# A change to a kernel

A Trainium2 kernel in raw Bass. Each change is traced through the code before it is run; then its result is given, and at the end why.

## The inputs

From the reference program:

~~~python
D_MODEL = 1024
BATCH = 1
SEQ = 256
DEPTH = 2
CONV_WIDTH = D_MODEL // 2
CONV_HEADS = 8
CONV_K = 3
POOL_WIDTH = D_MODEL // 2
POOL_WINDOWS = (2, 4, 8, 16)
POOL_GROUPS = len(POOL_WINDOWS)
POOL_GROUP_DIM = POOL_WIDTH // POOL_GROUPS
MIX_WIDTH = CONV_WIDTH + POOL_WIDTH
IN_COLS = 4 * CONV_WIDTH + 2 * POOL_WIDTH
NORM_EPS = 1e-6
N_MIXERS = 4
HEAD_DIM = 64
Q_BLOCK = 128
D_FF = 2816
EPS = 1e-6
NEG = -1e30
FORCE = 1e9
NSA_HQ = 16
NSA_HKV = 4
CMP_BLOCK = 32
CMP_STRIDE = 16
CMP_HIDDEN = 256
SEL_BLOCK = 64
SEL_TOPK = 16
NSA_WINDOW = 512
NSA_IN = NSA_HQ * HEAD_DIM + 6 * NSA_HKV * HEAD_DIM + 3 * NSA_HQ
DIFF_H = 8
DIFF_IN = 3 * DIFF_H * 2 * HEAD_DIM
GDN_H = 8
GDN_DK = 128
GDN_DV = 128
GDN_CONV = 4
GDN_CHUNK = 64
GDN_QKV = GDN_H * (2 * GDN_DK + GDN_DV)
GDN_IN = GDN_QKV + 2 * GDN_H + GDN_H * GDN_DV
SWA_HQ = 16
SWA_HKV = 4
SWA_WINDOW = 128
SWA_IN = (SWA_HQ + 2 * SWA_HKV) * HEAD_DIM
f32 = jnp.float32
_drawn_inputs = setup_inputs
def setup_inputs(seed=0):
    out = dict(first_inputs(seed))
    for name, value in second_inputs(seed + 1).items():
        if name != "x":
            out[name + "_2"] = value
    return out
def setup_inputs(seed=0):
    import zlib
    import numpy as np
    out = dict(_drawn_inputs(seed))
    spreads = {}
    factors = {'g_post': 2.785,
     'ffn1_norm_2': 5.364,
     'mix_norm_2': 3.338,
     'ffn2_norm_2': 6.351,
     'nsa_q_norm_2': 8.0,
     'nsa_k_norm_2': 8.0,
     'nsa_cmp_pos_2': 8.0,
     'diff_q_norm_2': 5.885,
     'diff_k_norm_2': 7.162,
     'diff_subln_2': 7.621}
    for name, (base, spread) in spreads.items():
        noise = np.random.default_rng([zlib.crc32(name.encode()), seed]).standard_normal(out[name].shape)
        drawn = base * np.exp(spread * noise) if base else spread * noise
        out[name] = __import__('jax').numpy.asarray(drawn.astype(out[name].dtype))
    for name, factor in factors.items():
        out[name] = (out[name] * factor).astype(out[name].dtype)
    return out
~~~

## The kernel

This version passes the check below. Parts that the changes do not touch are left out, as marked.

~~~python
import math
from contextlib import ExitStack
import concourse.bass as bass
from concourse import mybir
from concourse.alu_op_type import AluOpType as ALU
F32 = mybir.dt.float32
F32R = mybir.dt.float32r
I32 = mybir.dt.int32
ACT = mybir.ActivationFunctionType
AX = mybir.AxisListType
P = 128
T = 256
TT = T // P
D = 1024
KD = D // P
EPS = 1e-6
NEG = -1e30
CW = 512
IN1 = 6 * CW
WINDOWS = (2, 4, 8, 16)
DFF = 2816
NPAIR = DFF // 256
DH = 64
HQ = 16
HKV = 4
G = HQ // HKV
CMP_HIDDEN = 256
CMP_TILES = 32 * DH // P
NCMP = T // 16 - 1
# ... lines 30 to 32 left out
LAM_INIT = 0.8 - 0.6 * math.exp(-0.3)
RAW = 3
SPL = 3
LEAD = SPL - 1
CH = 2048
CC = 256
A_GPRE, A_GPOST, A_F1, A_MIX, A_F2, A_POOL, A_CONV, A_N = 0, 16, 32, 48, 64, 80, 88, 112
B_BADA, B_POS, B_NQ, B_NK, B_DQ, B_DK, B_SUB, B_N = 0, 48, 80, 81, 84, 85, 86, 87
IN1_ORDER = [8, 9, 0, 1, 4, 5, 10, 11, 6, 7, 2, 3]
DIFF_ORDER = [0, 4, 1, 5, 8, 2, 6, 9, 3, 7, 10, 11]
# ... lines 43 to 48 stand in the diff
ENTRY_NSA, ENTRY_DIFF = 1, 4
OUT_BLK, OUT_NSA, OUT_DIFF = (0, 1), 3, 6
OUT_FFN = {0: 2, 1: 4, 2: 5, 3: 7}
class Tally:
    def __init__(self, sem):
        self.sem, self.n, self.it, self.per = sem, 0, None, 0
    def add(self, ins):
        ins.then_inc(self.sem, 1)
        self.n += 1
        return self.n
    def value(self, n):
        return n if self.it is None else n + self.it * self.per
# ... lines 61 to 71 stand in the diff
        if side:
            items.append(side.pop(0))
    items += [("w", "out1", 1, c) for c in OUT1_ORDER]
    def ffn(q):
        got = []
        for j in range(NPAIR):
            got += [("w", "fin", q, j, 0), ("w", "fin", q, j, 1)]
            if j:
                got.append(("w", "fout", q, j - 1))
        return got + [("w", "fout", q, NPAIR - 1)]
    items += ffn(0)
    items += [("w", "nsa", c) for c in NSA_ORDER[:10]]
    items += [("w", "cmp", 0, half) for half in range(2)]
    items += [("w", "nsa", NSA_ORDER[10])]
    items += [("w", "cmp", 1, half) for half in range(2)]
# ... lines 87 to 92 left out
def two_blocks_kernel(nc, a, out):
    ctx = ExitStack()
    with ctx:
        def sb(name, shape, dt=F32):
            return ctx.enter_context(nc.sbuf_tensor(name, shape, dt))
        def sem(name):
            return ctx.enter_context(nc.semaphore(name))
        x = sb("x", [P, TT, D])
        xn = sb("xn", [P, TT, D])
        proj = sb("proj", [P, 2 * 3072])
        pf = proj[:, :].rearrange("p (k t) -> p k t", t=T)
        raw = sb("raw", [P, RAW, CH])
# ... lines 105 to 107 left out
        hT_hi, hT_lo = hT[:, 0], hT[:, 1]
        sT_hi = sb("sT_hi", [P, KD, T], F32R)
        sT_lo = sb("sT_lo", [P, KD, T], F32R)
        bias = sb("bias", [P, HQ, T])
        wpool = bias[:, 0:4, :].rearrange("p (l g) n -> p l (g n)", l=2).rearrange("p l (g n) -> p l g n", g=4)
# ... lines 113 to 116 left out
        ident = sb("ident", [P, P])
        ones = sb("ones", [P, P])
        colA = sb("colA", [P, A_N])
        colB = sb("colB", [P, B_N])
        w2 = sb("w2", [P, 2, 2, DH])
        lam = sb("lam", [P, 4, DH])
        lam_s = sb("lam_s", [P, 8])
        count_fix = sb("count_fix", [P, 4, 16])
        pos1 = sb("pos1", [P, 16])
        cact = sb("cact", [P, KD])
# ... lines 127 to 129 left out
        gate_col = sb("gate_col", [P, KD])
        gq = sb("gq", [P, 2])
        gsub = sb("gsub", [P, 1])
# ... lines 133 to 137 left out
        nt0 = sb("nt0", [P, 64])
        nt1 = sb("nt1", [P, 64])
        nt2 = sb("nt2", [P, 64])
        scratch = sb("scratch", [P, 2048])
        region = sb("region", [P, 7 * 1024])
        acc_ada = region[:, 0:3072]
        diag = xn[:, 0, :]
# ... lines 145 to 155 stand in the diff
        rdiag = xn[:, 0, 0:T]
        rsB = xn[:, 1, 0:T]
        qT = region[:, 0:2048].rearrange("p (h t) -> p h t", t=T)
        kT = region[:, 2048:4096].rearrange("p (h t) -> p h t", t=T)
        sc = region[:, 4096:7168].rearrange("p (b n) -> p b n", b=3)
        pT = scratch.rearrange("p (b n) -> p b n", b=2)
        dsq = pT[:, :, 512:1024]
# ... lines 163 to 183 left out
        otmp = region[:, 6144:6656]
        wtmp = proj[:, wt0:wt0 + 512]
        whi_f, hT_hi_f, sT_hi_f, cmp_hi_f = (v.bitcast(F32) for v in (whi[:, :, :], hT_hi, sT_hi[:, :, :], cmp_hi))
        acc = ctx.enter_context(nc.psum_tensor("acc", [P, 8, 512], F32))
        raw_landed = [sem(f"raw_landed{i}") for i in range(RAW)]
        params_landed = sem("params_landed")
        x_landed = sem("x_landed")
        wsmall_landed = sem("wsmall_landed")
        out_stored = sem("out_stored")
        consts_ready = sem("consts_ready")
# ... lines 194 to 196 left out
        raw_done = sem("raw_done")
        chunk_used = sem("chunk_used")
        cols_ready = sem("cols_ready")
        colsd_ready = sem("colsd_ready")
        cact_ready = sem("cact_ready")
# ... lines 202 to 212 left out
        hg_ready = sem("hg_ready")
        hT_hi_ready = sem("hT_hi_ready")
        hT_ready = sem("hT_ready")
        rsB_ps = sem("rsB_ps")
        scaled = sem("scaled")
        part_ready = sem("part_ready")
        turned = sem("turned")
# ... lines 220 to 227 stand in the diff
        gated = sem("gated")
        s_ready = sem("s_ready")
        dve_step = sem("dve_step")
        act_step = sem("act_step")
        kc_ps = sem("kc_ps")
        cmpr_ready = sem("cmpr_ready")
        g_turned = sem("g_turned")
# ... lines 235 to 274 left out
        items = stream_items()
# ... lines 276 to 326 left out
        def landed_value(r, it=0):
            return it * (16 * 6 // RAW) + 16 * (r // RAW + 1)
        block = ctx.enter_context(nc.Block())
        @block.sync
        def _(sp):
            def load(r):
                if r >= RAW:
                    sp.wait_ge(raw_done, r - RAW + 1)
                src = source(items[r])
                sp.dma_start(raw_view(r % RAW, src), src).then_inc(raw_landed[r % RAW], 16)
            def ffn_loads(q, r0):
# ... lines 338 to 341 left out
                with sp.Fori(0, 4) as it:
                    for c in range(6):
                        r, j = r0 + 5 + c, 2 + c // 3
                        sp.wait_ge(raw_done, it * 6 + (r - RAW + 1))
                        if c % 3 < 2:
                            src = w_in_v[:, :, bass.ds(it * (2 * CC) + ((c % 3) * DFF + j * CC), CC)]
                            dst = raw_view(r % RAW, w_in_v[:, :, 0:CC])
                        else:
                            src = w_out_v[:, bass.ds(it * 2 + (j - 1), 1)].rearrange("p c k n -> p (c k) n")
                            dst = raw_view(r % RAW, w_out_v[:, 0])
                        sp.dma_start(dst, src).then_inc(raw_landed[r % RAW], 16)
# ... lines 353 to 369 left out
        def _(pool):
            steps = Tally(pool_step)
            def step(ins):
                pool.wait_ge(pool_step, steps.add(ins))
            step(nc.gpsimd.memset(power[:, :], -0.5))
            step(nc.gpsimd.memset(ident[:, :], 0.0))
            step(nc.gpsimd.affine_select(out=ident[:, :], in_=ident[:, :], compare_op=ALU.not_equal, fill=1.0,
                                         base=0, pattern=[[-1, P]], channel_multiplier=1))
            nc.gpsimd.iota(pos1[:, :], pattern=[[1, 16]], base=1, channel_multiplier=0,
                           allow_small_or_imprecise_dtypes=True).then_inc(consts_ready, 1)
            nc.gpsimd.memset(ones[:, :], 1.0).then_inc(consts_ready, 1)
# ... lines 381 to 393 left out
            for c in range(2):
                for at, name, n in ((B_NQ, "nsa_q_norm_2", 1), (B_NK, "nsa_k_norm_2", 3), (B_DQ, "diff_q_norm_2", 1),
                                    (B_DK, "diff_k_norm_2", 1)):
                    src = a[name][0] if n == 3 else a[name]
                    pool.dma_start(rowsB[at:at + n, c * DH:(c + 1) * DH], src).then_inc(params_landed, 16)
                    n_params += 1
            pool.dma_start(rowsB[B_SUB:B_N, :], a["diff_subln_2"]).then_inc(params_landed, 16)
            n_params += 1
            pool.dma_start(wpool[:, :, :, :], a["w_pool"].rearrange("l g c d -> c l g d")).then_inc(wsmall_landed, 16)
            pool.dma_start(w2[:, :, :, :], a["nsa_cmp_w2_2"][0].rearrange("v (k p) d -> p v k d", p=P))\
               .then_inc(wsmall_landed, 16)
            pool.dma_start(lam[:, :, :], a["diff_lambda_2"][0].partition_broadcast(P)).then_inc(wsmall_landed, 16)
            assert n_params == N_PARAMS
            def inverse_rms(n_ss, at=0):
                for tt in range(TT):
                    pool.wait_ge(ss_ready, n_ss + tt + 1)
                    mean = ms[:, at + tt:at + tt + 1]
                    step(nc.gpsimd.tensor_scalar(mean, stat[:, at + tt:at + tt + 1], EPS, None, ALU.add))
                    nc.gpsimd.tensor_tensor(rs[:, at + tt:at + tt + 1], mean, power[:, 0:1], ALU.pow)\
                      .then_inc(rs_ready, 1)
            def inverse_x(e):
                for tt in range(TT):
                    pool.wait_ge(ss_ready, 8 + 2 * e + tt + 1)
                    mean = ms[:, tt:tt + 1]
                    step(nc.gpsimd.tensor_scalar(mean, stat[:, tt:tt + 1], EPS, None, ALU.add))
                    step(nc.gpsimd.tensor_tensor(rsx[:, tt:tt + 1], mean, power[:, 0:1], ALU.pow))
                    step(nc.gpsimd.tensor_scalar(rsx[:, 2 + tt:3 + tt], rsx[:, tt:tt + 1], 0.5, None, ALU.mult))
                    if e not in (ENTRY_NSA, ENTRY_DIFF):
                        step(nc.gpsimd.tensor_scalar(rdiag[:, tt * P:(tt + 1) * P], ident[:, :], rsx[:, tt:tt + 1],
                                                     None, ALU.mult))
                    pool.sem_inc(rs_ready, 1)
            step(nc.gpsimd.iota(dist[:, :], pattern=[[-1, T]], base=P, channel_multiplier=1,
# ... lines 426 to 460 stand in the diff
            for h in range(HQ):
                slope = 2.0 ** (-0.5 * (h + 1))
                step(nc.gpsimd.tensor_scalar(bias[:, h, :], dist[:, :], -slope, None, ALU.mult))
                step(nc.gpsimd.affine_select(out=bias[:, h, :], in_=bias[:, h, :], compare_op=ALU.is_ge,
                                             fill=NEG, base=P, pattern=[[-1, T]], channel_multiplier=1))
                step(nc.gpsimd.tensor_scalar(bias_c[:, :, h, :], dist_c[:, :, :], -slope, None, ALU.mult))
                step(nc.gpsimd.affine_select(out=bias_c[:, :, h, :], in_=bias_c[:, :, h, :], compare_op=ALU.is_ge,
                                             fill=NEG, base=-31, pattern=[[P, TT], [-16, NCMP]],
                                             channel_multiplier=1))
            step(nc.gpsimd.memset(kblk[:, :, :], 0.0))
            step(nc.gpsimd.memset(sel[:, :, :], 0.0))
            for f in range(2):
                v = sel[:, f, :].rearrange("p (j g n) -> p j g n", j=2, g=G)
                step(nc.gpsimd.affine_select(out=v, in_=v, compare_op=ALU.not_equal, fill=1.0, base=-2 * NCMP * f,
                                             pattern=[[-NCMP, 2], [0, G], [-1, NCMP]], channel_multiplier=1))
            step(nc.gpsimd.memset(vmask[:, :], 1.0))
            step(nc.gpsimd.affine_select(out=vmask[:, :], in_=vmask[:, :], compare_op=ALU.is_ge, fill=0.0, base=0,
                                         pattern=[[-NCMP, 8]], channel_multiplier=1))
            step(nc.gpsimd.affine_select(out=vmask[:, :], in_=vmask[:, :], compare_op=ALU.is_ge, fill=0.0,
                                         base=NCMP - 1, pattern=[[NCMP, 8]], channel_multiplier=-1))
            step(nc.gpsimd.memset(dist_c[:, :, :], 1.0))
            nc.gpsimd.affine_select(out=dist_c[:, :, :], in_=dist_c[:, :, :], compare_op=ALU.is_ge, fill=0.0,
                                    base=-31, pattern=[[P, TT], [-16, NCMP]],
                                    channel_multiplier=1).then_inc(bias_ready, 1)
# ... lines 485 to 562 left out
        def _(act):
            steps = Tally(act_step)
            def step(ins):
                act.wait_ge(act_step, steps.value(steps.add(ins)))
            act.dma_start(rowsC[:, :], a["c"].rearrange("b (k p) -> (b k) p", p=P)).then_inc(c_landed, 16)
            split_at = [0]
            def split_hi(w, it=0, n=CH):
                r = w_raw[w]
                act.wait_ge(raw_landed[r % RAW], landed_value(r, it))
                if w >= SPL:
                    act.wait_ge(chunk_used, it * 6 + (w - SPL + 1))
                nc.scalar.activation(whi[:, w % SPL, 0:n], raw[:, r % RAW, 0:n], ACT.Copy).then_inc(hi_ready, 1)
            def split_to(w):
                while split_at[0] <= min(w, NW - 1):
                    split_hi(split_at[0], n=size(items[w_raw[split_at[0]]]))
                    split_at[0] += 1
            def sumsq(n_x):
                for tt in range(TT):
                    act.wait_ge(x_ready, 2 * n_x + tt + 1)
                    step(nc.scalar.activation(scratch[:, tt * D:(tt + 1) * D], x[:, tt, :], ACT.Square,
                                              scale=D ** -0.5, accum_out=stat[:, tt:tt + 1]))
                    act.sem_inc(ss_ready, 1)
            def sumsq_tile(e, tt):
                act.wait_ge(x_ready, 2 * (e + 1) + tt + 1)
                step(nc.scalar.activation(scratch[:, tt * D:(tt + 1) * D], x[:, tt, :], ACT.Square,
                                          scale=D ** -0.5, accum_out=stat[:, tt:tt + 1]))
                act.sem_inc(ss_ready, 1)
# ... lines 590 to 604 left out
            def to_features(f, dst, scale=None, shift=None):
                for kt in range(KD):
                    if kt % 2 == 0:
                        act.wait_ge(turned, 4 * f + kt // 2 + 1)
                    src = acc[:, kt // 2, (kt % 2) * T:(kt % 2) * T + T]
                    if shift is not None:
                        nc.scalar.activation(h1[:, kt, :], src, ACT.Identity, bias=shift(kt), scale=scale(kt))\
                          .then_inc(feat_hi, 1)
                    elif scale is not None:
                        nc.scalar.activation(dst[:, kt, :], src, ACT.Copy, scale=scale(kt)).then_inc(feat_hi, 1)
                    else:
                        nc.scalar.activation(dst[:, kt, :], src, ACT.Copy).then_inc(feat_hi, 1)
            def ffn(q):
                w0 = w_at[("fin", q, 0, 0)]
# ... lines 619 to 621 left out
                def part_a(j, it=0):
                    act.wait_ge(chunk_used, it * 6 + (w0 + pair_at(j) + 1))
                    if (q, j) >= (0, 1):
                        act.wait_ge(gated, it * 2 + (NPAIR * q + j))
                    nc.scalar.activation(silu_a[:, j % 2, :].rearrange("p (f t) -> p f t", t=T),
                                         acc[:, 0:2, T:2 * T], ACT.Copy).then_inc(part_ready, 1)
                def part_b(j, it=0):
                    act.wait_ge(chunk_used, it * 6 + (w0 + pair_at(j) + 2))
# ... lines 630 to 632 left out
                for j in range(2):
                    split_to(w0 + pair_at(j) + LEAD)
                    part_a(j)
                    silu_pair(j)
                    split_to(w0 + pair_at(j) + 1 + LEAD)
                    part_b(j)
                split_to(w0 + 4 + LEAD)
                with act.Fori(0, 4) as it:
                    for c in range(6):
                        split_hi(w0 + 5 + c + LEAD, it)
                        if c % 3 == 0:
                            part_a(2 + c // 3, it)
                            silu_pair(2 + c // 3, it)
                        if c % 3 == 1:
                            part_b(2 + c // 3, it)
# ... lines 648 to 655 stand in the diff
                act.wait_ge(chunk_used, w + 1)
                src = acc[:, n % 4, :]
                if width is not None:
                    src = src.rearrange("p (t n) -> p t n", t=TT)[:, :, 0:width]
                nc.scalar.activation(dst, src, func).then_inc(proj_ready, 1)
            def evict_scaled(n, w, dst, width, e, banks=4):
                act.wait_ge(chunk_used, w + 1)
                if n == 0:
                    act.wait_ge(rs_ready, 8 + 2 * e + TT)
                for tt in range(TT):
                    ins = nc.scalar.activation(dst[:, tt], acc[:, n % banks, tt * T:tt * T + width], ACT.Copy,
                                               scale=rsx[:, tt:tt + 1])
                ins.then_inc(proj_ready, 1)
            act.wait_ge(c_ps, 1)
            nc.scalar.activation(cact[:, :], acc[:, 7, 0:KD], ACT.Silu).then_inc(cact_ready, 1)
            nc.scalar.activation(lam_s[:, 7:8], acc[:, 7, 0:1], ACT.Copy).then_inc(silu_ready, 1)
            for l in range(2):
                if l == 0:
                    act.wait_ge(x_landed, 16)
                    for tt in range(TT):
                        step(nc.scalar.activation(scratch[:, tt * D:(tt + 1) * D], x[:, tt, :], ACT.Square,
                                                  scale=D ** -0.5, accum_out=stat[:, tt:tt + 1]))
                        act.sem_inc(ss_ready, 1)
                else:
                    sumsq(0)
                split_to(w_at[("in1", l, IN1_ORDER[0])])
                act.wait_ge(diag_ready, 1 if l == 0 else 4)
                to_features(l, hT_hi, scale=lambda kt: gain1[:, l, kt:kt + 1], shift=lambda kt: shift1[:, l, kt:kt + 1])
                for n, c in enumerate(IN1_ORDER):
                    w = w_at[("in1", l, c)]
# ... lines 686 to 691 stand in the diff
                for c in OUT1_ORDER[:3]:
                    split_to(w_at[("out1", l, c)] + LEAD)
                for tt in range(TT):
                    bank_complete(act, l, 2 * tt + 1)
                    step(nc.scalar.activation(scratch[:, tt * D:(tt + 1) * D],
                                              acc[:, 4 + 2 * tt:6 + 2 * tt, :].rearrange("p b n -> p (b n)"),
                                              ACT.Square, scale=D ** -0.5, accum_out=stat[:, 2 + tt:3 + tt]))
                    act.sem_inc(ss_ready, 1)
# ... lines 700 to 708 left out
            def square_k():
                act.wait_ge(proj_ready, 24 + 2)
                src = pj[:, :, 1536:2560].rearrange("p t (b n) -> p t b n", b=2)[:, :, :, 0:256]
                nc.scalar.activation(xn[:, :, 512:1024].rearrange("p t (b n) -> p t b n", b=2), src, ACT.Square)\
                  .then_inc(qsq_ready, 1)
            def square_q(h):
                act.wait_ge(proj_ready, 24 + NSA_ORDER.index(h) + 1)
# ... lines 716 to 753 left out
            def copy_gelu(kv):
                act.wait_ge(g_turned, kv + 1)
                nc.scalar.activation(cmp_g[:, kv].rearrange("p c n -> p (c n)"),
                                     acc[:, 1 if kv else 4, 0:2 * HKV * NCMP], ACT.Copy).then_inc(g_sb, 1)
# ... lines 758 to 761 left out
            def gates_exp():
                act.wait_ge(proj_ready, 24 + 4)
                nc.scalar.activation(gates[:, :, :], pj[:, :, NSA_IN - NGATE:NSA_IN], ACT.Exp, scale=-1.0)\
                  .then_inc(gexp_ready, 1)
            def cmpk_square():
# ... lines 767 to 769 left out
                act.sem_inc(cmpk_sq, 1)
            def copy_kblk():
                act.wait_ge(kcn_ps, 1)
                act.wait_ge(bias_ready, 1)
                for e in range(2):
                    half = slice(e * DH, (e + 1) * DH)
                    nc.scalar.activation(kblk[half, :, e * NCMP:(e + 1) * NCMP],
                                         acc[half, 4, 384:384 + HKV * NCMP].rearrange("p (h n) -> p h n", h=HKV),
                                         ACT.Copy, scale=colB[half, B_NK:B_NK + 1]).then_inc(cmp_sb, 1)
            def copy_v60():
                act.wait_ge(cmpv_ps, 1)
                nc.scalar.activation(v60, acc[0:HKV * NCMP, 1, 256:256 + DH], ACT.Copy).then_inc(cmp_sb, 1)
# ... lines 782 to 893 left out
            def copy_probs(hp, tt):
# ... lines 895 to 898 left out
                nc.scalar.activation(pT[:, k % 2, 0:n], acc[:, probs_bank(hp), 0:n], ACT.Copy).then_inc(pT_act, 1)
            def evict_o(hp, tt):
                k = TT * hp + tt
                act.wait_ge(pv_ps, diff_step(hp, tt))
                for h in range(2):
                    ins = nc.scalar.activation(xn[:, tt, (2 * hp + h) * P:(2 * hp + h + 1) * P],
                                               acc[:, o_bank(hp), tt * T + h * P:tt * T + (h + 1) * P], ACT.Copy,
                                               scale=psums[:, k % 4, 4 + h:5 + h])
# ... lines 907 to 911 left out
            def turned_o_hi(hp):
                act.wait_ge(o_turned, 4 + hp + 1)
                nc.scalar.activation(sT_hi[:, 2 * hp:2 * hp + 2, :],
                                     acc[:, turned_o_bank(hp), :].rearrange("p (h t) -> p h t", h=2), ACT.Copy,
                                     scale=gsub[:, 0:1]).then_inc(oT_hi, 1)
            enter(ENTRY_DIFF, d0)
            act.wait_ge(gexp_ready, 2)
            nc.scalar.activation(lam_s[:, 2:4], lam_s[:, 0:2], ACT.Exp).then_inc(gexp_ready, 1)
# ... lines 920 to 976 left out
        def _(dve):
            steps = Tally(dve_step)
            def step(ins):
                dve.wait_ge(dve_step, steps.value(steps.add(ins)))
            raw_at = [0]
            def split_lo(r, n, w, it=0):
                dve.wait_ge(hi_ready, it * 6 + (w + 1))
                nc.vector.tensor_tensor(wlo[:, w % SPL, 0:n], raw[:, r % RAW, 0:n], whi_f[:, w % SPL, 0:n],
                                        ALU.subtract).then_inc(raw_done, 1)
            def add_row(dst, v, kt):
                if kt == 0:
                    return nc.vector.tensor_scalar(dst, v, cact[:, 0:1], None, ALU.mult)
                return nc.vector.scalar_tensor_tensor(out=dst, in0=v, scalar=cact[:, kt:kt + 1], in1=dst,
# ... lines 990 to 996 stand in the diff
                        dve.wait_ge(mod_ps, 2)
                    dst = acc_ada[:, 2 * D:3 * D]
                    step(add_row(dst, raw[:, r % RAW, 0:D], 2 * c))
                    add_row(dst, raw[:, r % RAW, D:2 * D], 2 * c + 1).then_inc(raw_done, 1)
                dve.wait_ge(raw_done, r + 1)
                if (kind, c) == ("gate", 3) or (kind, l, c) == ("ada", 1, KD - 1):
                    dve.sem_inc(ada_ready, 1)
            def stream_to(w):
                end = w_raw[min(w, NW - 1)] + 1
                while raw_at[0] < end:
                    r = raw_at[0]
                    if items[r][0] != "w":
                        accumulate_ada(r, *items[r])
                    else:
                        split_lo(r, size(items[r]), w_raw.index(r))
                    raw_at[0] += 1
# ... lines 1013 to 1029 left out
            def to_features(f, dst_hi, dst_lo, scale=None):
                for kt in range(KD):
                    if kt % 2 == 0:
                        dve.wait_ge(feat_hi, 8 * f + kt + 2)
                    src = acc[:, kt // 2, (kt % 2) * T:(kt % 2) * T + T]
                    if scale is not None:
                        nc.vector.scalar_tensor_tensor(out=dst_lo[:, kt, :], in0=src, scalar=scale(kt),
                                                       in1=dst_hi[:, kt, :], op0=ALU.mult, op1=ALU.subtract)\
                          .then_inc(feat_ready, 1)
                    else:
                        nc.vector.tensor_tensor(dst_lo[:, kt, :], src, dst_hi[:, kt, :], ALU.subtract)\
                          .then_inc(feat_ready, 1)
# ... lines 1042 to 1049 left out
            def entry_lo(e, tt):
                for hf in range(2):
                    dve.wait_ge(hT_hi_ready, 4 * e + 2 * tt + hf + 1)
                    nc.vector.tensor_tensor(turn_bank(hT_lo, tt, hf), turn_bank(h1, tt, hf),
                                            turn_bank(hT_hi_f, tt, hf), ALU.subtract).then_inc(hT_ready, 1)
# ... lines 1055 to 1067 left out
            def ffn(q):
                w0, r0 = w_at[("fin", q, 0, 0)], w_raw[w_at[("fin", q, 0, 0)]]
                def scale_a(j, it=0):
                    dve.wait_ge(chunk_used, it * 6 + (w0 + pair_at(j) + 1))
# ... lines 1072 to 1076 left out
                def gate_pair(j, it=0):
                    dve.wait_ge(chunk_used, it * 6 + (w0 + pair_at(j) + 2))
# ... lines 1079 to 1085 left out
                    sv = sact.rearrange("p (k t) -> p k t", t=T)
                    step(nc.vector.tensor_copy(sT_hi[:, at, :], sv))
                    nc.vector.tensor_tensor(sT_lo[:, at, :], sv, sT_hi_f[:, at, :], ALU.subtract).then_inc(s_ready, 1)
# ... lines 1089 to 1114 left out
            def ada_chunks(n):
                for _ in range(n):
                    accumulate_ada(raw_at[0], *items[raw_at[0]])
                    raw_at[0] += 1
            dve.wait_ge(cact_ready, 1)
# ... lines 1120 to 1126 left out
            dve.sem_inc(colsd_ready, 1)
            nc.vector.memset(otmp[:, 0:1], 0.0).then_inc(gated, 1)
            nc.vector.memset(otmp[:, 1:2], 0.0).then_inc(scaled, 1)
            def modulation(l, part):
                dve.wait_ge(mod_ps, 2 * l + part + 1)
                if part == 0:
# ... lines 1133 to 1137 left out
                    dve.sem_inc(diag_ready, 1)
                else:
                    step(nc.vector.tensor_tensor(mod[:, 16:24], acc[:, 4, 16:24],
                                                 colB[:, 24 * l + 16:24 * l + 24], ALU.add))
                    step(nc.vector.tensor_tensor(gate_col[:, :], mod[:, 16:24],
                                                 colA[:, A_GPOST + 8 * l:A_GPOST + 8 * l + 8], ALU.mult))
                    shape = [P, KD, P]
                    step(nc.vector.tensor_tensor(diag.rearrange("p (k n) -> p k n", k=KD),
                                                 ident[:, :].unsqueeze(1).to_broadcast(shape),
                                                 gate_col[:, :].unsqueeze(2).to_broadcast(shape), ALU.mult))
                    dve.sem_inc(diag_ready, 2)
            def y_split(k0, n):
                for k in range(k0, k0 + n, 2):
# ... lines 1151 to 1189 stand in the diff
                        for g in range(4):
                            step(nc.vector.scalar_tensor_tensor(
                                out=y1[:, 4 + g, :], in0=acc[:, 6 + g // 2, (g % 2) * T:(g % 2) * T + T],
                                scalar=colA[:, A_POOL + 4 * l + g:A_POOL + 4 * l + g + 1], in1=pf[:, 20 + g, :],
# ... lines 1194 to 1203 stand in the diff
                    step(nc.vector.tensor_tensor(y1[:, 2 * hf:2 * hf + 2, :], v1[:, 2 * hf:2 * hf + 2, :],
                                                 pf[:, 4 + 2 * hf:6 + 2 * hf, :], ALU.mult))
                    y_split(2 * hf, 2)
                n_proj += 12
                for c in OUT1_ORDER[:3]:
                    stream_to(w_at[("out1", l, c)] + LEAD)
                dve.wait_ge(gate_sb, l + 1)
                for tt in range(TT):
# ... lines 1212 to 1218 left out
                    nc.vector.scalar_tensor_tensor(out=x[:, tt, :], in0=xn[:, tt, :], scalar=rs[:, 2 + tt:3 + tt],
                                                   in1=x[:, tt, :], op0=ALU.mult, op1=ALU.add).then_inc(x_ready, 1)
# ... lines 1221 to 1231 left out
            def combine(p):
# ... lines 1233 to 1235 left out
                if s[0] == "cmp":
# ... lines 1237 to 1245 left out
                    nc.vector.tensor_tensor(ov, ov, wtmp, ALU.add).then_inc(combined, 1)
# ... lines 1247 to 1260 left out
                else:
                    step(nc.vector.tensor_tensor(wtmp[:, 0:CC].rearrange("p (m d) -> p m d", d=DH), Ov, rb, ALU.mult))
                    nc.vector.tensor_tensor(ov, ov, wtmp[:, 0:CC], ALU.add).then_inc(combined, 1)
                dve.wait_ge(combined, p + 1)
            def nsa_max(p):
# ... lines 1266 to 1270 left out
                if s[0] == "cmp":
                    flat = sc[:, b, 0:8 * n].rearrange("p (m n) -> p m n", m=8)
                    nc.vector.tensor_tensor(flat, acc[:, 2 + p % 2, 0:8 * n].rearrange("p (m n) -> p m n", m=8),
                                            bias_c[:, s[2], 8 * s[1]:8 * s[1] + 8], ALU.add).then_inc(s_free, 1)
                    dve.wait_ge(s_free, p + 1)
                    step(nc.vector.tensor_reduce(out=nmax[:, b, 0:8], in_=flat, axis=AX.X, op=ALU.max))
                    nc.vector.tensor_tensor(flat, flat, nmax[:, b, 0:8].unsqueeze(2).to_broadcast([P, 8, n]),
                                            ALU.subtract).then_inc(scored, 1)
# ... lines 1279 to 1286 left out
                nc.vector.tensor_reduce(out=nmax[:, b, 0:4], in_=sc[:, b, 0:4 * n].rearrange("p (m n) -> p m n", m=4),
                                        axis=AX.X, op=ALU.max, negate=True).then_inc(scored, 1)
# ... lines 1289 to 1295 left out
            def reduce_k():
                dve.wait_ge(qsq_ready, 1)
                nc.vector.tensor_reduce(out=stat[:, 0:16].rearrange("p (t g) -> p t g", t=TT),
                                        in_=xn[:, :, 512:1024].rearrange("p t (g d) -> p t g d", d=DH), axis=AX.X,
                                        op=ALU.add).then_inc(sq_free, 1)
# ... lines 1301 to 1505 left out
            def reduce_o(hp):
                dve.wait_ge(osq_ready, hp + 1)
                nc.vector.tensor_reduce(out=stat[:, 16 * hp:16 * hp + 4].rearrange("p (t h) -> p t h", t=TT),
                                        in_=pd3[:, :, 0, of_pair(hp)].rearrange("p t (h d) -> p t h d", d=P),
                                        axis=AX.X, op=ALU.add).then_inc(oss_ready, 1)
# ... lines 1511 to 1587 left out
        def _(pe):
# ... lines 1589 to 1608 left out
            def cols_by_tokens(w, bank, it=0, first=None, entry=None):
# ... lines 1610 to 1612 left out
                for ft in range(2):
                    o = acc[:, bank, ft * T:(ft + 1) * T]
                    cs = slice(ft * P, (ft + 1) * P)
                    for kt in range(KD):
                        if first is not None and ft == 0 and kt % 2 == 0:
                            pe.wait_ge(feat_ready, 8 * first + kt + 2)
# ... lines 1619 to 1672 left out
            def out_pair(w_a, kts_a, ready_a, w_b, kts_b, ready_b, entry=None):
# ... lines 1674 to 1693 left out
                if entry is not None:
                    turn_x(entry, 0)
                part(w_b, kts_b, 1, 1).then_inc(chunk_used, 1)
            pe.wait_ge(consts_ready, 2)
            pe.wait_ge(c_landed, 16)
            nc.tensor.transpose(acc[:, 7, 0:KD], rowsC[:, :], ident[0:KD, 0:KD]).then_inc(c_ps, 1)
            pe.wait_ge(params_landed, 16 * N_PARAMS)
            nc.tensor.transpose(acc[:, 4, 0:A_N], rowsA[0:A_N, :], ident[0:A_N, 0:A_N])
            nc.tensor.transpose(acc[:, 5, 0:B_N], rowsB[0:B_N, :], ident[0:B_N, 0:B_N]).then_inc(cols_ready, 1)
            def sum_modulation(l, part):
                pe.wait_ge(ada_ready, 2 * l + part)
                b = 4 if part else 0
                for j in (range(0, 16) if part == 0 else range(16, 24)):
                    ins = nc.tensor.matmul(acc[:, b, j:j + 1], acc_ada[:, j * P:(j + 1) * P], ones[:, 0:1],
# ... lines 1708 to 1722 stand in the diff
                if l:
                    turn(l)
                for n, c in enumerate(IN1_ORDER):
                    w = w_at[("in1", l, c)]
                    chunk_ready(w)
# ... lines 1728 to 1739 stand in the diff
                    if n == 10:
                        pe.wait_ge(diag_ready, 3 * (l + 1) if l == 0 else 6)
                        for nh in range(2):
                            ins = nc.tensor.matmul(acc[:, 4 + nh, :], ones[:, :], diag[:, nh * 512:(nh + 1) * 512],
                                                   start=True, stop=True)
                        ins.then_inc(gate_ps, 1)
                n_proj += 12
                pe.wait_ge(gate_sb, l + 1)
                for n, c in enumerate(OUT1_ORDER[:2]):
                    w = w_at[("out1", l, c)]
# ... lines 1750 to 1752 left out
                c, d = OUT1_ORDER[2:]
# ... lines 1754 to 1758 left out
            def ffn(q, n_s):
# ... lines 1760 to 1763 left out
                w0 = w_at[("fin", q, 0, 0)]
# ... lines 1765 to 1797 left out
            def nsa_half(i, tt):
                c = NSA_ORDER[i if i < 10 else 10]
                w, n, bank = w_at[("nsa", c)], NGATE if c == 10 else CC, i % 2
                if tt == 0:
                    chunk_ready(w)
                    if i >= 2:
                        pe.wait_ge(proj_ready, 24 + i - 1)
                token_half(w, bank, tt, n, ENTRY_NSA if i == 0 else None)
            def cmp_chunk(kv, half):
                w = w_at[("cmp", kv, half)]
                chunk_ready(w)
                if half == 0:
                    pe.wait_ge(cmpr_ready, 2 * kv + 2)
                    if kv == 0:
                        pe.wait_ge(proj_ready, 24 + 9)
# ... lines 1813 to 2277 left out
def kernel(**inputs):
# ... lines 2279 to 2284 left out
    for name in _USED:
        arr = _np.ascontiguousarray(inputs[name])
        arrays[f"in_{name}_dram"] = arr
        args[name] = nc.dram_tensor(f"in_{name}_dram", arr.shape, _mybir.dt.from_np(arr.dtype),
                                    kind="ExternalInput").ap()
# ... lines 2290 to 2293 left out
~~~

## The check

Each version is built for the chip and then run in the instruction-level simulator with its race detector on. The run must end, and the outputs must be finite and agree with the reference within bounds. A version can fail by a data race, a semaphore race, a deadlock, NaN or inf, wrong values, a read of memory that it has not written, or a refusal by the build. The simulator fills memory that was never written with NaN and refuses most reads of bytes that still belong to an earlier tile. The race detector takes semaphore waits and drains, with what follows from them, as order. Queue order serves between TensorE's matmuls and transposes, except in the row-tile case below; on another engine it does not order a compute instruction's write after an earlier compute instruction's read, whatever the distance. It also counts as data races, when nothing orders them, two engines on one PSUM bank and 32-partition quadrant, reads included; two matmuls from different row tiles of one tiling mode into one bank and quadrant; and two Pool instructions in which different Q7 cores both read or both write the same 16 partitions, the cores being counted from each operand's start partition. A wait on an engine's compute instruction covers its earlier compute instructions. Most reads of SBUF or PSUM bytes last written under another tensor's name are refused, padding included.

## Change 1, to the kernel above

~~~diff
--- before.py
+++ after.py
@@ -43,6 +43,7 @@
 NHP = DIFF_H // 2
 SEED = 0x5F3759DF - 0x400000 - 2 ** 31
 OUT1_ORDER = [2, 3, 0, 1]
+SIDE_CHUNKS = (1, 2, 3, 4, 6, 7, 8, 9)
 NSA_ORDER = [6, 8, 0, 10, 7, 1, 9, 4, 2, 5, 3]
 N_NSA_SQ = 1 + HKV
 ENTRY_FFN = {0: 0, 1: 2, 2: 3, 3: 5}
@@ -61,11 +62,14 @@
 def stream_items():
     items = [("ada", 0, kt) for kt in range(KD)]
     side = [("gate", 0, c) for c in range(4)] + [("ada", 1, kt) for kt in range(KD)]
-    for c in IN1_ORDER:
+    for n, c in enumerate(IN1_ORDER):
         items.append(("w", "in1", 0, c))
+        if n in SIDE_CHUNKS:
+            items.append(side.pop(0))
+    for c in OUT1_ORDER:
+        items.append(("w", "out1", 0, c))
         items.append(side.pop(0))
     assert not side
-    items += [("w", "out1", 0, c) for c in OUT1_ORDER]
     side = [("gate", 1, c) for c in range(4)]
     for c in IN1_ORDER:
         items.append(("w", "in1", 1, c))
@@ -145,11 +149,11 @@
         rowsA = region[:, 5120:5120 + P]
         rowsB = region[:, 5120 + P:5120 + 2 * P]
         y1 = region[:, 3072:5120].rearrange("p (k t) -> p k t", t=T)
-        pool_a = region[:, 5120:6144].rearrange("p (g t) -> p g t", t=T)
-        pool_b = region[:, 6144:7168].rearrange("p (g t) -> p g t", t=T)
-        z1 = pool_a
+        u_pool = region[:, 5120:6144].rearrange("p (t n) -> p t n", t=TT)
+        z1 = region[:, 6144:7168].rearrange("p (g t) -> p g t", t=T)
+        win0 = bias[:, 8:12, :]
+        win1 = bias[:, 12:14, :].rearrange("p h n -> p (h n)").rearrange("p (g t) -> p g t", t=P)
         v1 = scratch[:, 0:1024].rearrange("p (g t) -> p g t", t=T)
-        v2 = scratch[:, 1024:2048].rearrange("p (g t) -> p g t", t=T)
         silu_a = region[:, 4096:5120].rearrange("p (b n) -> p b n", b=2)
         sact = region[:, 5120:5632]
         h1 = region[:, 5120:7168].rearrange("p (k t) -> p k t", t=T)
@@ -220,8 +224,12 @@
         feat_hi = sem("feat_hi")
         feat_ready = sem("feat_ready")
         proj_ready = sem("proj_ready")
-        pooled_ready = sem("pooled_ready")
-        conv_ready = sem("conv_ready")
+        win_ready = sem("win_ready")
+        shift_rows = sem("shift_rows")
+        u_ps = sem("u_ps")
+        u_ready = sem("u_ready")
+        z_ready = sem("z_ready")
+        tap_ready = sem("tap_ready")
         mixed_ps = sem("mixed_ps")
         y_ps = sem("y_ps")
         silu_ready = sem("silu_ready")
@@ -426,35 +434,26 @@
                                 allow_small_or_imprecise_dtypes=True))
             step(nc.gpsimd.iota(dist_c[:, :, :], pattern=[[P, TT], [-16, NCMP]], base=-31, channel_multiplier=1,
                                 allow_small_or_imprecise_dtypes=True))
-            def pooling(l):
-                p0 = pf[:, 16:20, :]
-                src, dst = p0, pool_a
-                for g, d in enumerate((1, 2, 4, 8)):
-                    step(nc.gpsimd.tensor_copy(dst[:, g:4, 0:d], src[:, g:4, 0:d]))
-                    step(nc.gpsimd.tensor_tensor(dst[:, g:4, d:T], src[:, g:4, d:T], src[:, g:4, 0:T - d], ALU.add))
-                    src, dst = dst, (pool_b if dst is pool_a else pool_a)
+            def windows():
                 for g, w in enumerate(WINDOWS):
-                    sv = (pool_a if g % 2 == 0 else pool_b)[:, g, :]
-                    step(nc.gpsimd.tensor_tensor(sv[:, 0:16], sv[:, 0:16], count_fix[:, g, :], ALU.mult))
-                    step(nc.gpsimd.tensor_scalar(sv, sv, 1.0 / w, None, ALU.mult))
-                    step(nc.gpsimd.tensor_tensor(pool_b[:, g, :], sv, p0[:, g, :], ALU.subtract))
-                pool.sem_inc(pooled_ready, 1)
-            def conv(l):
-                step(nc.gpsimd.tensor_tensor(z1[:, :, :], pf[:, 8:12, :], pf[:, 0:4, :], ALU.mult))
-                tap = lambda j, n: colA[:, A_CONV + 12 * l + 4 * j:A_CONV + 12 * l + 4 * j + 4].unsqueeze(2)\
-                    .to_broadcast([P, 4, n])
-                step(nc.gpsimd.tensor_tensor(v1[:, :, :], z1[:, :, :], tap(2, T), ALU.mult))
-                for j, d in ((1, 1), (0, 2)):
-                    step(nc.gpsimd.tensor_tensor(v2[:, :, d:T], z1[:, :, 0:T - d], tap(j, T - d), ALU.mult))
-                    step(nc.gpsimd.tensor_tensor(v1[:, :, d:T], v1[:, :, d:T], v2[:, :, d:T], ALU.add))
-                pool.sem_inc(conv_ready, 1)
+                    m = win0[:, g, :]
+                    step(nc.gpsimd.memset(m, 1.0 / w))
+                    step(nc.gpsimd.affine_select(out=m, in_=m, compare_op=ALU.is_ge, fill=0.0, base=0,
+                                                 pattern=[[1, T]], channel_multiplier=-1))
+                    step(nc.gpsimd.affine_select(out=m, in_=m, compare_op=ALU.is_ge, fill=0.0, base=w - 1,
+                                                 pattern=[[-1, T]], channel_multiplier=1))
+                    step(nc.gpsimd.tensor_tensor(win1[:, g, :], m[:, 0:P], ident[:, :], ALU.subtract))
+                pool.wait_ge(colsd_ready, 2)
+                for g in range(4):
+                    m = win0[:, g, :]
+                    step(nc.gpsimd.tensor_tensor(m[:, 0:16], m[:, 0:16], count_fix[:, g, :], ALU.mult))
+                    step(nc.gpsimd.tensor_tensor(m[:, 0:P], m[:, 0:P], ident[:, :], ALU.subtract))
+                pool.sem_inc(win_ready, 1)
+            inverse_rms(0)
+            windows()
             for l in range(2):
-                inverse_rms(4 * l)
-                pool.wait_ge(colsd_ready, 2)
-                pool.wait_ge(proj_ready, 12 * l + 2)
-                pooling(l)
-                pool.wait_ge(proj_ready, 12 * l + 6)
-                conv(l)
+                if l:
+                    inverse_rms(4 * l)
                 inverse_rms(4 * l + 2, at=2)
             inverse_x(0)
             pool.wait_ge(x_ready, 4)
@@ -648,8 +647,8 @@
                 split_at[0] = w0 + 29 + LEAD
                 split_to(w0 + 29 + LEAD)
                 part_a(10)
+                split_to(w0 + 30 + LEAD)
                 silu_pair(10)
-                split_to(w0 + 30 + LEAD)
                 part_b(10)
                 split_to(w0 + 31 + LEAD)
             def evict(n, w, dst, func=ACT.Copy, width=None):
@@ -686,6 +685,16 @@
                     split_to(w + LEAD)
                     func = ACT.Silu if c in (6, 7, 10, 11) else ACT.Copy
                     evict(n, w, proj[:, c * 512:(c + 1) * 512], func)
+                    if n == 3:
+                        act.wait_ge(u_ps, l + 1)
+                        for tt in range(TT):
+                            nc.scalar.activation(u_pool[:, tt, :], acc[:, 4 + tt, :], ACT.Copy).then_inc(u_ready, 1)
+                    if n == 6:
+                        act.wait_ge(z_ready, l + 1)
+                        tap = A_CONV + 12 * l + 8
+                        for g in range(4):
+                            nc.scalar.activation(v1[:, g, :], z1[:, g, :], ACT.Copy,
+                                                 scale=colA[:, tap + g:tap + g + 1]).then_inc(tap_ready, 1)
                 act.wait_ge(gate_ps, l + 1)
                 nc.scalar.activation(gate_row[:, :], acc[:, 4:6, :].rearrange("p b n -> p (b n)"), ACT.Copy)\
                   .then_inc(gate_sb, 1)
@@ -990,7 +999,10 @@
                                                       op0=ALU.mult, op1=ALU.add)
             def accumulate_ada(r, kind, l, c):
                 dve.wait_ge(raw_landed[r % RAW], landed_value(r))
-                if kind == "ada":
+                if (kind, l, c) == ("ada", 0, KD - 1):
+                    add_row(acc_ada[:, 0:D], raw[:, r % RAW, 0:D], c).then_inc(shift_rows, 1)
+                    add_row(acc_ada[:, D:2 * D], raw[:, r % RAW, D:2 * D], c).then_inc(raw_done, 1)
+                elif kind == "ada":
                     add_row(acc_ada[:, 0:2 * D], raw[:, r % RAW, :], c).then_inc(raw_done, 1)
                 else:
                     if l == 1 and c == 0:
@@ -1151,39 +1163,36 @@
                     step(nc.vector.tensor_copy(sT_hi[:, k:k + 2, :], y1[:, k:k + 2, :]))
                     nc.vector.tensor_tensor(sT_lo[:, k:k + 2, :], y1[:, k:k + 2, :], sT_hi_f[:, k:k + 2, :],
                                             ALU.subtract).then_inc(s_ready, 1)
+            ada_chunks(3)
+            dve.wait_ge(consts_ready, 1)
+            step(nc.vector.reciprocal(pos1[:, :], pos1[:, :]))
+            for g, w in enumerate(WINDOWS):
+                step(nc.vector.tensor_scalar(count_fix[:, g, :], pos1[:, :], float(w), 1.0, ALU.mult, ALU.max))
+            step(nc.vector.tensor_scalar(gq[:, 0:1], colB[:, B_NQ:B_NQ + 1], DH ** -0.5, None, ALU.mult))
+            step(nc.vector.tensor_scalar(gq[:, 1:2], colB[:, B_DQ:B_DQ + 1], DH ** -0.5, None, ALU.mult))
+            step(nc.vector.tensor_scalar(gsub[:, :], colB[:, B_SUB:B_SUB + 1], 1.0 - LAM_INIT, None, ALU.mult))
+            dve.wait_ge(wsmall_landed, 48)
+            lp = otmp[:, 0:2 * DH].rearrange("p (a d) -> p a d", a=2)
+            lv = lam.rearrange("p (a b) d -> p a b d", b=2)
+            step(nc.vector.tensor_tensor(lp, lv[:, :, 0, :], lv[:, :, 1, :], ALU.mult))
+            step(nc.vector.tensor_reduce(out=lam_s[:, 0:2], in_=lp, axis=AX.X, op=ALU.add))
+            dve.sem_inc(colsd_ready, 1)
             n_ss = 0
             n_proj = 0
             for l in range(2):
                 if l == 0:
-                    ada_chunks(2)
+                    stream_to(0)
                     modulation(0, 0)
-                    dve.sem_inc(raw_done, 1)
-                    raw_at[0] += 1
-                    stream_to(0)
                 else:
                     normalise(n_ss)
                 n_ss += 2
-                for kt in range(KD):
-                    dve.wait_ge(feat_hi, 8 * l + kt + 1)
-                    step(nc.vector.tensor_copy(hT_hi[:, kt, :], h1[:, kt, :]))
-                    nc.vector.tensor_tensor(hT_lo[:, kt, :], h1[:, kt, :], hT_hi_f[:, kt, :], ALU.subtract)\
-                      .then_inc(feat_ready, 1)
+                for kt in range(0, KD, 2):
+                    dve.wait_ge(feat_hi, 8 * l + kt + 2)
+                    step(nc.vector.tensor_copy(hT_hi[:, kt:kt + 2, :], h1[:, kt:kt + 2, :]))
+                    nc.vector.tensor_tensor(hT_lo[:, kt:kt + 2, :], h1[:, kt:kt + 2, :], hT_hi_f[:, kt:kt + 2, :],
+                                            ALU.subtract).then_inc(feat_ready, 2)
                 for n, c in enumerate(IN1_ORDER):
                     stream_to(w_at[("in1", l, c)] + LEAD)
-                    if n == 0 and l == 0:
-                        dve.wait_ge(consts_ready, 1)
-                        step(nc.vector.reciprocal(pos1[:, :], pos1[:, :]))
-                        for g, w in enumerate(WINDOWS):
-                            step(nc.vector.tensor_scalar(count_fix[:, g, :], pos1[:, :], float(w), 1.0, ALU.mult, ALU.max))
-                        step(nc.vector.tensor_scalar(gq[:, 0:1], colB[:, B_NQ:B_NQ + 1], DH ** -0.5, None, ALU.mult))
-                        step(nc.vector.tensor_scalar(gq[:, 1:2], colB[:, B_DQ:B_DQ + 1], DH ** -0.5, None, ALU.mult))
-                        step(nc.vector.tensor_scalar(gsub[:, :], colB[:, B_SUB:B_SUB + 1], 1.0 - LAM_INIT, None, ALU.mult))
-                        dve.wait_ge(wsmall_landed, 48)
-                        lp = otmp[:, 0:2 * DH].rearrange("p (a d) -> p a d", a=2)
-                        lv = lam.rearrange("p (a b) d -> p a b d", b=2)
-                        step(nc.vector.tensor_tensor(lp, lv[:, :, 0, :], lv[:, :, 1, :], ALU.mult))
-                        step(nc.vector.tensor_reduce(out=lam_s[:, 0:2], in_=lp, axis=AX.X, op=ALU.add))
-                        dve.sem_inc(colsd_ready, 1)
                     if n == 8:
                         dve.wait_ge(proj_ready, n_proj + 8)
                         dve.wait_ge(mixed_ps, l + 1)
@@ -1194,10 +1203,19 @@
                                 op0=ALU.mult, op1=ALU.mult))
                         y_split(4, 4)
                     if n == 6:
+                        dve.wait_ge(proj_ready, n_proj + 6)
+                        nc.vector.tensor_tensor(z1[:, :, :], pf[:, 8:12, :], pf[:, 0:4, :], ALU.mult).then_inc(z_ready, 1)
                         modulation(l, 1)
+                    if n == 7:
+                        tap = A_CONV + 12 * l
+                        dve.wait_ge(tap_ready, 4 * (l + 1))
+                        for j, d in ((1, 1), (0, 2)):
+                            for g in range(4):
+                                step(nc.vector.scalar_tensor_tensor(
+                                    out=v1[:, g, d:T], in0=z1[:, g, 0:T - d], scalar=colA[:, tap + 4 * j + g:tap + 4 * j + g + 1],
+                                    in1=v1[:, g, d:T], op0=ALU.mult, op1=ALU.add))
                     if n == 10:
                         dve.wait_ge(proj_ready, n_proj + 10)
-                        dve.wait_ge(conv_ready, l + 1)
                         step(nc.vector.tensor_tensor(v1[:, :, :], v1[:, :, :], pf[:, 12:16, :], ALU.mult))
                 for hf in range(2):
                     dve.wait_ge(proj_ready, n_proj + 11 + hf)
@@ -1708,15 +1726,12 @@
                                            start=True, stop=True)
                 ins.then_inc(mod_ps, 1)
             turn(0)
-            pe.wait_ge(raw_done, KD - 1)
+            pe.wait_ge(shift_rows, 1)
             for j in range(16):
-                nc.tensor.matmul(acc[:, 6, j:j + 1], acc_ada[:, j * P:(j + 1) * P], ones[:, 0:1], start=j == 0,
-                                 stop=False, skip_group_check=True)
-            pe.wait_ge(cact_ready, 1)
-            pe.wait_ge(raw_landed[(KD - 1) % RAW], landed_value(KD - 1))
-            for j in range(16):
-                ins = nc.tensor.matmul(acc[:, 6, j:j + 1], raw[:, (KD - 1) % RAW, j * P:(j + 1) * P],
-                                       cact[:, KD - 1:KD], start=False, stop=True, skip_group_check=True)
+                if j == 8:
+                    pe.wait_ge(raw_done, KD)
+                ins = nc.tensor.matmul(acc[:, 6, j:j + 1], acc_ada[:, j * P:(j + 1) * P], ones[:, 0:1],
+                                       start=True, stop=True)
             ins.then_inc(mod_ps, 1)
             n_s = n_proj = 0
             for l in range(2):
@@ -1728,12 +1743,21 @@
                     if n >= 4:
                         pe.wait_ge(proj_ready, n_proj + n - 3)
                     cols_by_tokens(w, n % 4, first=l if n == 0 else None)
-                    if n == 6:
+                    if n == 3:
                         pe.wait_ge(wsmall_landed, 48)
-                        pe.wait_ge(pooled_ready, l + 1)
+                        for tt in range(TT):
+                            for g in range(4):
+                                ins = nc.tensor.matmul(acc[:, 4 + tt, g * P:(g + 1) * P],
+                                                       pf[:, 16 + g, tt * P:(tt + 1) * P], wpool[:, l, g, :],
+                                                       start=True, stop=True)
+                        ins.then_inc(u_ps, 1)
+                    if n == 4:
+                        pe.wait_ge(win_ready, 1)
+                        pe.wait_ge(u_ready, TT * (l + 1))
                         for g in range(4):
-                            ins = nc.tensor.matmul(acc[:, 6 + g // 2, (g % 2) * T:(g % 2) * T + T], wpool[:, l, g, :],
-                                                   pool_b[:, g, :], start=True, stop=True)
+                            o, gs = acc[:, 6 + g // 2, (g % 2) * T:(g % 2) * T + T], slice(g * P, (g + 1) * P)
+                            nc.tensor.matmul(o, u_pool[:, 0, gs], win0[:, g, :], start=True, stop=False)
+                            ins = nc.tensor.matmul(o[:, P:T], u_pool[:, 1, gs], win1[:, g, :], start=False, stop=True)
                         ins.then_inc(mixed_ps, 1)
                     if n == 5:
                         sum_modulation(l, 1)
~~~

### Trace

1. The diff, hunk by hunk.
 - `SIDE_CHUNKS` and `stream_items`: the order of the raw items for block 0.
 - Views: `pool_a`, `pool_b` and `v2` go. `u_pool` is region 5120:6144, `z1` is region 6144:7168, and `win0`/`win1` are bias 8:12 and 12:14.
 - Semaphores: `pooled_ready` and `conv_ready` go. `win_ready`, `shift_rows`, `u_ps`, `u_ready`, `z_ready` and `tap_ready` come.
 - Pool: `pooling` and `conv` are replaced by `windows`, and `inverse_rms(0)` stands ahead of it.
 - ACT: one `split_to` moves above `silu_pair(10)`. `in1` gains a copy of banks 4 and 5 at n=3 and tap scaling at n=6.
 - DVE: the last ada chunk is split in two, constants move earlier, features go in pairs, and `z1` and two taps are added.
 - PE: the shift/scale sums now read `acc_ada` only. The u matmuls come at n=3 (banks 4, 5) and the window matmuls at n=4 (banks 6, 7).

2. Stream. `side` has 4 + 8 = 12 items. Eight go behind n = 1,2,3,4,6,7,8,9 and four behind the out1 chunks, so `assert not side` holds. Gate 3 follows n=4. DVE passes it in `stream_to` at n=3, which reaches w=5, before PE's `ada_ready` wait at n=5. The item ("ada",1,7) follows out1 position 3. `stream_to(w_at[("out1", l, c)] + LEAD)` for position 2 reaches w=16, the first in1 chunk of block 1, and so passes it. Closed.

3. Raw count at the start. The old code had PE wait `raw_done` at 7, with `ada_chunks(2)` as the last call, so five chunks lie in lines left out. Now 5 + 3 = 8, then `stream_to(0)` takes r=8. PE reads columns 0:1024 after `shift_rows` 1 (j = 0..7) and 1024:2048 after `raw_done` 8. The first `add_row` raises `shift_rows`, and the second raises `raw_done`. Closed.

4. Window values. For source row p, the selects keep t-p >= 0 and w-1+p-t >= 0. `win1` takes the first 128 columns less identity before the count correction, which suits source tokens 128..255. `win0` is then corrected in columns 0:16 and reduced by identity. The u matmul gives u[t,d] = sum over c of p[c,t]·w[c,d], and the window matmul contracts over t. This equals the old pooled product. Each window group starts with `start=True`, and its second matmul accumulates on columns whose bits that start has just set. The next group's start clears bits of a finished group only, which the Trainium skill's PSUM page allows. Values agree.

5. Does the Pool's later write of `bias` meet PE's reads of `win0`? The loop over HQ follows `pool.wait_ge(x_ready, 4)`, which comes after block 1's out1. That lies behind the window matmuls on PE's queue. Closed. In `windows`, every instruction is in `step`, and all operands start at partition 0.

6. Moved DVE constants. `lp` lies in region 6144:6272, where `memset(otmp[:, 0:1])` wrote earlier. The `raw_done` waits in `ada_chunks(3)` cover those memsets. ACT writes `h1` over the area only after `diag_ready`, behind the stepped reduce. Closed.

7. `z1` over `h1`: is DVE's write ordered after its own reads of `h1`? `proj_ready` at n_proj+6 comes from ACT evictions, which waited for PE, which waited for `feat_ready`. Closed. The taps wait for `tap_ready` 4·(l+1), and each tap is stepped.

8. PE at n=3. The new matmul reads `pf[:, 16 + g, tt * P:(tt + 1) * P]` for g = 0..3, which is pf 16..19. In `IN1_ORDER` these are c=8 (n=0, pf 16,17) and c=9 (n=1, pf 18,19). ACT writes them in `evict(n, w, proj[:, c * 512:(c + 1) * 512], func)`, raising `proj_ready` to 1 and 2. Which wait puts PE's read behind `proj_ready` 2?
 - `if n >= 4: pe.wait_ge(proj_ready, n_proj + n - 3)` does not run at n=3. It would reach value 2 only at n=5.
 - The added lines wait only `pe.wait_ge(wsmall_landed, 48)`, which is raised by DMA.
 - The old mixing matmul waited `pooled_ready`, behind Pool's `proj_ready` wait at 12·l+2. Both are gone.

9. Can the order follow indirectly from `chunk_ready(3)`? Its body is left out, but it takes only w, so it can stand for no more than chunk 3's splits.
 - On ACT, n=0 runs `split_to(2)` and then evict 0. n=1 runs `split_to(3)` and then evict 1. The hi split of chunk 3 is therefore issued after evict 0 and before evict 1.
 - DVE's low split of chunk 3 waits `hi_ready` 4. In order before it come low splits of chunks 0..2 and gate 0 and 1, and for these gates `accumulate_ada` waits only `raw_landed` and DVE's own `dve_step` and `raw_done`.
 - DVE waits for no `proj_ready` before n=8 in the old code and n=6 in the new.
 So the chain to PE covers evict 0, hence pf 16,17, but not evict 1. PE's read of pf 18,19 for g = 2 and 3 has no order against ACT's write of the same bytes.

10. Is there a reverse order, from PE's read to ACT's write? ACT's evict 1 waits `chunk_used` 2, which comes before n=2 and n=3. No order exists in either direction. PE's long work on chunks 2 and 3 probably puts the write first in time, so values may well come out right, but the detector counts only waits and drains. In block 1 the same holds: `proj_ready` 14 is not waited for at n=3 there either.

11. Remaining places. Banks 4 and 5: PE waits `u_ready` 2·(l+1) at n=4, before `sum_modulation` writes bank 4 at n=5. Banks 6 and 7: DVE's block 0 reads at n=8 come before out1. Deadlock: ACT at n=3 has already run `split_to` for w=5, and the u matmuls need nothing later from ACT. At n=6, DVE's `stream_to` needs the hi split of w=8, which ACT issues before it waits `z_ready`. At the ffn tail, the moved split of w0+32 needs `chunk_used` w0+30, which `part_a(10)` has already waited for, taking `pair_at(10)` as 29. All closed.

12. Weighing. Orders, counts and values hold elsewhere. The u matmul at n=3 reads the second half of the pooled features with no semaphore from ACT's eviction of c=9. This is met in block 0 on every schedule as a missing order. The forecast is a data race on `proj` between ACT and PE. The remaining doubt lies in the unseen body of `chunk_ready`.

Verdict before the run: it fails with a data race (chance of passing: 9 in 100).

### Result

The version failed with a data race.

~~~text
RaceCondition: Single-core race (core 0)
READ(proj) without proper synchronization with prior op WRITE(proj) which is Activation instruction #19, but this READ is only synchronized with Activation instructions through #18.
Prior Instruction I-1116 : ACT Activation wait:S[chunk_used]>=2 out=[dt.float32@proj_set+4608:[[6144, 128], [1, 512]]] in=[dt.float32@acc_set+512:[[4096, 128], [1, 512]], 0, 1, 0] func=ActivationFunctionType.Copy  update:S[proj_ready]++1
Current Instruction I-4452 :  PE Matmult out=[dt.float32@acc_set+2304:[[4096, 128], [1, 128]]] in=[dt.float32@bias_set+256:[[4096, 128], [1, 128]], dt.float32@proj_set+4608:[[6144, 128], [1, 128]]] start_tensor_calc=True stop_tensor_calc=True tile_size=(128, 128) tile_position=(0, 0) 
~~~

## Trying a fix

Steps 8 and 9 found this fault. Activation instruction #19 is evict 1 of `c=9`, with `chunk_used` at 2, and the Matmult reads its bytes at `proj_set+4608`, pf 18. PE is ordered only through #18, so a wait for `proj_ready` at `n_proj + 2` is missing.

~~~diff
--- before.py
+++ after.py
@@ -1746,4 +1746,5 @@
                     if n == 3:
                         pe.wait_ge(wsmall_landed, 48)
+                        pe.wait_ge(proj_ready, n_proj + 2)
                         for tt in range(TT):
                             for g in range(4):
~~~

Evictions raise `proj_ready` in order, so `n_proj + 2` covers pf 16 to 19 in both blocks. ACT's evict 1 needs only `chunk_used` 2, which PE raised before n=3, so no deadlock follows. The main risk is a second fault that the first one hid, in the other new orders: `win0`, `u_pool`, `z1` over earlier users of `region`, or banks 4 to 7. The trace closed the ones it examined, which leaves moderate doubt. Chance of passing: 77 in 100.

The patched version passed the check.

The pass confirms that the wait closes the race in both blocks, and the check found no second fault behind it; the patched version was not run on a chip. The patch cures the fault: the wait names the increment of the very write that the u matmuls read, and every line of the change stays. It gives up only PE's freedom to start those matmuls before evict 1 has ended. Placing the same wait just before the first g = 2 matmul would order less; g = 0 and 1 would need no wait of their own, since evict 0 comes before Activation #18, through which PE was already ordered.

## Why change 1 failed

The rule that decides is the check's own, that waits and drains count as order, and the Trainium skill's architecture page has its ground: engines run in parallel and meet only through semaphores. Before the change Pool read these features behind its own `proj_ready` wait, and PE's mixing matmul came after `pooled_ready`. The missing order is therefore real on a chip; whether stale data would actually be read depends on timing and was not run.

The trace in hindsight. Steps 8 and 9 decided it, and both hold. Step 9 worked around the left-out body of `chunk_ready`; the result settles that doubt, since the message orders PE only through Activation #18. Step 11's `pair_at(10)` of 29 also rests on a left-out line, and step 3 inferred five earlier chunks; the pass of the patched version fits both. Block 1's same gap (step 10) was not reached in the failing run, and the `n_proj + 2` of the patched version covers it. The trace named no second fault, and none appeared.

To carry over. When work moves from one engine to another, list the waits the removed block held on its inputs, and check that at its new, earlier place in the loop the new reader is ordered after each producer's write, by its own wait or through a chain of other waits.
